# A change to a kernel

A Trainium2 kernel in raw Bass. Each change is traced through the code before it is run; then its result is given, and at the end why.

## The inputs

From the reference program:

~~~python
D_MODEL = 2048
BATCH = 1
SEQ = 256
DEPTH = 1
CHUNK = 64
Q_BLOCK = 128
N_MEM = 256
EPS = 1e-6
MLA_HEADS = 16
Q_LORA_RANK = 512
KV_LORA_RANK = 512
QK_NOPE_DIM = 128
QK_ROPE_DIM = 64
V_HEAD_DIM = 128
ROPE_BASE = 10000.0
MLA_WIDTH = MLA_HEADS * V_HEAD_DIM
MLSTM_HEADS = 8
MLSTM_QK_DIM = 128
MLSTM_V_DIM = 256
MLSTM_CONV = 4
MLSTM_QK_WIDTH = MLSTM_HEADS * MLSTM_QK_DIM
MLSTM_V_WIDTH = MLSTM_HEADS * MLSTM_V_DIM
CROSS_HEADS = 4
CROSS_HEAD_DIM = 128
CROSS_WIDTH = CROSS_HEADS * CROSS_HEAD_DIM
D_FF = 5632
FFN_CONV = 3
IN_SPLITS = (Q_LORA_RANK, KV_LORA_RANK, QK_ROPE_DIM,
             MLSTM_QK_WIDTH, MLSTM_QK_WIDTH, MLSTM_V_WIDTH, MLSTM_HEADS, MLSTM_HEADS, MLSTM_V_WIDTH,
             D_MODEL, D_MODEL)
IN_WIDTH = (Q_LORA_RANK + KV_LORA_RANK + QK_ROPE_DIM + 2 * MLSTM_QK_WIDTH + MLSTM_V_WIDTH
            + 2 * MLSTM_HEADS + MLSTM_V_WIDTH + 2 * D_MODEL)
kernel_name = "hybrid_mla_mlstm_gated_streaming_layer"
~~~

The reference program's inputs, by name, type and shape:

~~~text
x: float32 [1, 256, 2048]
mem: float32 [1, 256, 2048]
positions: int32 [1, 256]
g_mix: float32 [1, 2048]
w_in: float32 [1, 2048, 11344]
g_qa: float32 [1, 512]
w_qb: float32 [1, 512, 3072]
g_kva: float32 [1, 512]
w_kvb: float32 [1, 512, 4096]
g_qn_nope: float32 [1, 128]
g_qn_pe: float32 [1, 64]
g_kn_nope: float32 [1, 128]
g_kn_pe: float32 [1, 64]
conv_qk: float32 [1, 4, 2048]
b_if: float32 [1, 16]
g_hnorm: float32 [1, 8, 256]
p_a: float32 [1, 2048, 2048]
p_b: float32 [1, 2048, 2048]
w_out: float32 [1, 2048, 2048]
g_cross: float32 [1, 2048]
g_mem: float32 [1, 2048]
wq_c: float32 [1, 2048, 512]
wk_c: float32 [1, 2048, 512]
wv_c: float32 [1, 2048, 512]
g_cq: float32 [1, 128]
g_ck: float32 [1, 128]
wo_c: float32 [1, 512, 2048]
g_ffn: float32 [1, 2048]
w_up: float32 [1, 2048, 11264]
conv_ffn: float32 [1, 3, 11264]
b_conv_ffn: float32 [1, 11264]
w_down: float32 [1, 5632, 2048]
~~~

## The kernel

This version passes the check below. Parts that the changes do not touch are left out, as marked.

~~~python
import math
import numpy as np
from contextlib import ExitStack
import concourse.bass as bass
from concourse import mybir
F32 = mybir.dt.float32
F32R = mybir.dt.float32r
BF16 = mybir.dt.bfloat16
I32 = mybir.dt.int32
ALU = mybir.AluOpType
ACT = mybir.ActivationFunctionType
AX_X = mybir.AxisListType.X
P = 128
D = 2048
T = 256
# ... lines 16 to 23 left out
NOPE, ROPE = 128, 64
# ... lines 25 to 30 left out
D_FF = 5632
FC = D_FF // P
CHUNK = 64
BLK = 512
NBLK = D // BLK
KPB = KC // 2
SLOTS = 4
# ... lines 38 to 46 left out
MBLOCKS = 7
MFORM = ({2: 0, 6: 1}, {2: 0, 4: 2, 6: 1}, {2: 3, 6: 4}, {2: 3, 4: 5, 6: 4}) + ({3: 6, 6: 7},) * 3
MFAST = [sorted(forms) for forms in MFORM]
MFIRST = [sum(len(at) for at in MFAST[:b]) for b in range(MBLOCKS + 1)]
MSUMS = MFIRST[MBLOCKS]
MFORMS = 8
G_GB = G_MERGE + MBLOCKS * 2 * KPB
# ... lines 54 to 68 left out
G_WO = G_CV + KPB
G_UP = G_WO + NBLK * 2
UP_ITER = D_FF // BLK
# ... lines 72 to 78 stand in the diff
    plain = [q for q in range(QN) if q not in fast]
    return [fast.pop(0) if p in at else plain.pop(0) for p in range(QN)]
ORDER = [_order(at) for at in FAST_AT]
FAST = [(j, p, ORDER[j][p] // 2 - 1) for j in range(2) for p in FAST_AT[j]]
G_END = G_DOWN + FC * 2
N5, N7, N6, N3 = (slice(i * P, (i + 1) * P) for i in range(4))
# ... lines 85 to 104 left out
def build(nc, x, x_t, mem, mem_by_feature, positions, cols_d, mats_d, stream, out):
    ctx = ExitStack()
    with ctx:
        def sb(name, shape, dt=F32):
            return ctx.enter_context(nc.sbuf_tensor(name, shape, dt))
        made = {}
        def sem(name):
            if name not in made:
                made[name] = ctx.enter_context(nc.semaphore(name))
            return made[name]
# ... lines 115 to 122 left out
        cols = sb("cols", [P, NCOLS])
        mats = sb("mats", [P, 5 * P])
        ident, rot = mats[:, 0:P], mats[:, P:2 * P]
        mean_nope, mean_pe, tri = mats[:, 2 * P:3 * P], mats[:, 3 * P:4 * P], mats[:, 4 * P:5 * P]
        tiny = sb("tiny", [P, 64])
        a_tok = sb("a_tok", [P, TT, 8])
        e_tok = sb("e_tok", [P, TT, 8])
        nr = region("n_rc", 8192, [("n_hi_c", [P, 2, BLK], F32R), ("n_sum_c", [P, 2, BLK], F32)],
                    [("n_pad_c", [P, 2, BLK], F32), ("n_lo_c", [P, 2, BLK], F32R)],
                    [("wn_hi", [P, 2, BLK], F32R), ("wn_sum", [P, 2, BLK], F32)],
# ... lines 133 to 138 stand in the diff
        ur = region("u_ru", KC * 2 * T * 4, [("u", [P, KC, 2, T], F32R)],
                    [("u_hi", [P, 4, BLK], F32R), ("h_hi_b", [P, 12, 2, T], F32R)],
                    [("wu_pad", [P, 4096], F32), ("wu_sum", [P, 4, BLK], F32), ("wu_hi", [P, 4, BLK], F32R)],
                    [("wu_pad2", [P, 4096], F32), ("wu_lo", [P, 4, BLK], F32R)])
        wu_sum, wu_hi, wu_lo = (ur[n] for n in ("wu_sum", "wu_hi", "wu_lo"))
        u, u_hi, h_hi_b = (ur[n] for n in ("u", "u_hi", "h_hi_b"))
        rb = region("rb_rc", 2 * 32768,
# ... lines 146 to 156 left out
                    [("h_lo", [P, FC, T], F32R), ("n_hi", [P, 7, BLK], F32R), ("n_lo_b", [P, 3, BLK], F32R)])
        nu_hi, nu_sum, pb, gsum, nu_lo = (rb[n] for n in ("nu_hi", "nu_sum", "pb", "gsum", "nu_lo"))
        y_a, y_b, qa_t, kv_t, mem_t = rb["y_a"], rb["y_b"], rb["qa_t"], rb["kv_t"], rb["mem_t"]
        m_st, mem_tok, mem_raw, ck, cv, cq, c_sq, c_p, c_pt, h_ff, h_lo, n_hi, n_sum_b, n_lo_b = (
            rb[n] for n in ("m_st", "mem_tok", "mem_raw", "ck", "cv", "cq", "c_sq", "c_p", "c_pt", "h_ff", "h_lo", "n_hi",
# ... lines 162 to 164 left out
        zz = region(
# ... lines 166 to 169 left out
            [("v_aug", [P, TT, ML_HEADS, DV1], F32), ("qk", [P, 16, T], F32),
             ("kpe", [P, 2, T], F32R), ("ncm", [8, T], F32), ("cos_g", [P, TT, ROPE], F32),
             ("sin_g", [P, TT, ROPE], F32),
             ("gq", [P, 2, T], F32), ("gk", [P, 2, T], F32), ("gp", [P, T], F32),
# ... lines 174 to 190 left out
            [("x_pad", [P, 4096], F32), ("yc", [P, 4, 2, T], F32R), ("x_pad2", [P, 2048], F32),
             ("x_tok", [P, TT, D], F32), ("x_sq", [P, TT, BLK], F32)],
            [("wn_pad", [P, 13312], F32), ("wn_raw", [P, 2, T], F32)],
# ... lines 194 to 200 stand in the diff
            zz[n] for n in ("x0_t", "x0_tok", "lat_tok", "kpx", "zi8", "zf8", "g8a", "g8b", "v_aug", "qk", "kpe",
                            "ncm", "cos_g", "sin_g", "gq", "gk", "gp", "gpe", "q_tok", "k_tok", "pe_parts", "pe_tok",
                            "v_pair", "pr", "prt", "r0_bc",
                            "sig", "k_st", "w_ml", "w_ml_hi", "v_st", "junk", "v_low", "w_low", "hn", "mg_t", "nm_hi", "nm_sum", "pa", "n_raw", "um_sum", "um_hi", "nm_lo", "um_lo", "x_sq", "yc",
                            "x_tok", "wn_raw", "ua", "ub", "xa", "xb", "u_sum", "r_diag", "r_bc", "n_sum_a",
                            "h_hi_c", "u_lo", "h_hi_a", "n_lo_a"))
# ... lines 207 to 216 left out
            return a.rearrange("p (t g) -> p t g", t=TT)
        def heads(a):
            return a.rearrange("p t (h d) -> p t h d", h=2)
# ... lines 220 to 229 stand in the diff
        def n_low(i):
            return n_lo_a[:, i, :] if i < 4 else n_lo_b[:, i - 4, :] if i < 7 else n_lo_c[:, i - 7, :]
        def n_high(i):
            return n_hi[:, i, :] if i < 7 else n_hi_c[:, i - 7, :]
        def n_homes(i, home):
            high, total, low, first = ((n_hi, n_sum_a, n_lo_a, 0), (n_hi, n_sum_b, n_lo_b, 4),
                                       (n_hi_c, n_sum_c, n_lo_c, 7))[home]
            at = bass.ds(i - first, 1)
            return high[:, bass.ds(i, 1) if home < 2 else at, :], total[:, at, :], low[:, at, :]
# ... lines 239 to 244 left out
        def m_fast(n):
            b, p = n // KPB, n % KPB
            return MFIRST[b] + MFAST[b].index(p) if b < MBLOCKS and p in MFAST[b] else None
# ... lines 248 to 251 left out
        def col(name, i=0, rows=slice(0, P)):
            c = COLS[name] + i
            return cols[rows, c:c + 1]
        def pair_rows(it):
            return bass.ds(2 * it, 2) if not isinstance(it, int) else slice(2 * it, 2 * it + 2)
# ... lines 257 to 266 left out
        def _(sp):
# ... lines 268 to 279 left out
            for g in (2, 3):
                x_rows(2 * g, 2 * g + 2).then_inc(sem(f"xt_landed{g}"), 16)
                sp.dma_start(w_raw[:, g, :], stream[g]).then_inc(landed[g], 16)
            for g in range(SLOTS):
                sp.wait_ge(lo_made, g + 1)
                x_rows(2 * (SLOTS + g), 2 * (SLOTS + g) + 2).then_inc(landed[g], 16)
                sp.dma_start(w_raw[:, g, :], stream[SLOTS + g]).then_inc(landed[g], 16)
            sp.dma_start(x0_tok[:, 0, :], x[0:P, :]).then_inc(sem("x_landed0"), 16)
            for g in range(SLOTS):
                sp.wait_ge(lo_made, SLOTS + g + 1)
                sp.dma_start(w_raw[:, g, :], stream[2 * SLOTS + g]).then_inc(landed[g], 16)
            sp.dma_start(x0_tok[:, 1, :], x[P:2 * P, :]).then_inc(sem("x_landed1"), 16)
            turns = G_END // SLOTS - 3
            with sp.Fori(0, turns) as j:
                for g in range(SLOTS):
                    sp.wait_ge(lo_made, SLOTS * j + (2 * SLOTS + g + 1))
                    sp.wait_ge(landed[g], 16)
                    sp.dma_start(w_raw[:, g, :],
                                 stream[bass.ds(SLOTS * j + (3 * SLOTS + g), 1)].rearrange("o p n -> p (o n)")
                                 ).then_inc(landed[g], 16)
            for g in range(G_END - G_END % SLOTS, G_END):
                sp.wait_ge(lo_made, g - SLOTS + 1)
                sp.dma_start(w_raw[:, g % SLOTS, :], stream[g]).then_inc(landed[g % SLOTS], 16)
# ... lines 303 to 311 stand in the diff
        def _(pool):
            pool.wait_ge(landed[3], 48)
            pool.dma_start(mats[:], mats_d).then_inc(sem("consts_landed"), 16)
            pool.dma_start(cols[:], cols_d).then_inc(sem("consts_landed"), 16)
            pool.dma_start(gq[:, 0, :].bitcast(I32), positions.partition_broadcast(P)).then_inc(sem("consts_landed"), 16)
            for h in range(ML_HEADS):
                pool.wait_ge(sem("mla_T"), 3 * h + 2)
# ... lines 319 to 325 left out
            for t in range(TT):
                pool.dma_start(x_tok[:, t, :], x[t * P:(t + 1) * P, :]).then_inc(sem(f"x_again{t}"), 16)
# ... lines 328 to 330 left out
        def _(pe):
            def by_tokens(pos, c, act, kc0, last_kc, banks, half_ready=False):
                s = pos.slot(c)
                for k in range(2):
# ... lines 335 to 341 left out
                    for t in range(TT):
                        a_hi, a_lo = (act[:, kc, half, t * P:(t + 1) * P] for half in (0, 1))
                        b_hi, b_lo = (w[:, s, k * BLK:(k + 1) * BLK] for w in (w_hi, w_lo))
# ... lines 345 to 349 left out
            def feature_tile(o, s, lo, hi, act, kc, first, last):
                a_hi, a_lo = act[:, kc, 0, :], act[:, kc, 1, :]
# ... lines 352 to 354 left out
            def by_features_wide(pos, c, act, kc0, bank):
                s = pos.slot(c)
                pe.wait_ge(lo_made, pos.n(c) + 1)
                def pair(k, kc):
                    for m in range(4):
                        lo = k * BLK + m * P
# ... lines 361 to 378 left out
            def spread(diag, bank):
                for t in range(TT):
                    mm = pe.matmul(ps[:, bank, t * P:(t + 1) * P], mean_nope, diag[:, t, :], start=True, stop=True,
                                   skip_group_check=True)
# ... lines 383 to 399 left out
            for c in range(KPB):
# ... lines 401 to 405 left out
                if c == 4:
# ... lines 407 to 409 left out
                    pe.matmul(ps[0:ROPE, ATT + 1, T:2 * T], rot[0:ROPE, 0:ROPE], kpx[:, 1, :], start=True, stop=True,
                              skip_group_check=True).then_inc(sem("kp_rot"), 1)
# ... lines 412 to 414 left out
            for c in range(KPB):
# ... lines 416 to 424 left out
                if c == 2:
                    pe.wait_ge(sem("rope_g"), 2)
                    for i in range(2):
                        for t in range(TT):
                            at = (2 * i + t) * ROPE
# ... lines 430 to 435 left out
            def mla_pass(pos, it, filler):
                def fill(i):
                    if filler == "qk":
                        by_features_wide(pos, 4 + i, u, 2 * i, GEMM)
                    else:
                        by_tokens(pos, 4 + i, u, 2 * i, KC - 1, GEMM if filler == "v" else GEMM + 2)
                def tokens(c, act, kc0, bank, width):
                    sl = pos.slot(c)
                    pe.wait_ge(lo_made, pos.n(c) + 1)
                    for k in range(2):
                        kc = kc0 + k
                        for t in range(TT):
                            a_hi, a_lo = (act[:, kc, half, t * P:(t + 1) * P] for half in (0, 1))
                            b_hi, b_lo = (w[:, sl, k * BLK:k * BLK + width] for w in (w_hi, w_lo))
                            o = ps[:, bank + t, 0:width]
                            pe.matmul(o, a_hi, b_hi, start=(kc == 0), stop=False)
                            pe.matmul(o, a_hi, b_lo, start=False, stop=False)
                            mm = pe.matmul(o, a_lo, b_hi, start=False, stop=(kc == LC - 1))
# ... lines 454 to 458 left out
                    pe.wait_ge(sem("ya_lo"), it)
                tokens(2, kv_t, 0, A2, BLK)
# ... lines 461 to 473 stand in the diff
                        mm = pe.transpose(ps[:, A1, h * T + t * P:h * T + (t + 1) * P],
                                          pe_parts[:, t, h, :, :].rearrange("p a d -> p (a d)"), ident)
                mm.then_inc(sem("mla_T"), 1)
# ... lines 477 to 481 left out
                mm.then_inc(sem("mla_T"), 1)
                fill(3)
                scores, probs_t = (A3, A1), (A0, A2)
                pe.wait_ge(sem("gq_made"), 2 * it + 2)
                pe.wait_ge(sem("gk_made"), it + 1)
                pe.wait_ge(sem("kpe_made"), 6)
                def score(h, t):
                    return ps[:, scores[h], t * P:t * P + (t + 1) * P], slice(t * P, (t + 1) * P), slice(0, (t + 1) * P)
                def rotated(h, t):
                    o, q, keys = score(h, t)
                    pe.matmul(o, gpe[:, h, q], kpe[:, 0, keys], start=False, stop=False, skip_group_check=True)
                    return pe.matmul(o, gpe[:, h, q], kpe[:, 1, keys], start=False, stop=True, skip_group_check=True)
                for h in range(2):
                    for t in range(TT):
                        o, q, keys = score(h, t)
                        pe.matmul(o, gq[:, h, q], gk[:, h, keys], start=(t == 0), stop=False, skip_group_check=True)
                for h in range(2):
                    o, q, keys = score(h, 0)
                    pe.matmul(o, gpe[:, h, q].bitcast(F32), gp[:, keys], start=False, stop=True, skip_group_check=True)
# ... lines 501 to 513 left out
                for h in range(2):
                    o = ps[:, A3, h * T:(h + 1) * T]
                    pe.matmul(o, v_pair[:, 0, h, :], prt[:, h, 0:T], start=(h == 0), stop=False,
                              skip_group_check=True)
# ... lines 518 to 525 left out
            def mlstm_pass(pos, j, bank):
                by_tokens(pos, 0, u, 0, KC - 1, bank)
                pe.wait_ge(sem("kv_staged"), 2 * j + 2)
                for i in range(2):
                    q_all = qk[:, bass.ds(2 * j + i, 1), :]
                    q_late = qk[:, bass.ds(2 * j + i, 1), P:T]
                    pe.matmul(ps[:, ATT + i, 0:T], k_st[:, i, 0:P], q_all, start=True, stop=True,
                              skip_group_check=True)
                    mm = pe.matmul(ps[:, ATT + i, T:T + P], k_st[:, i, P:T], q_late, start=True, stop=True,
                                   skip_group_check=True)
                mm.then_inc(sem("ml_scored"), 1)
                for c in (1, 2, 3):
                    by_tokens(pos, c, u, 2 * c, KC - 1, bank)
                pe.wait_ge(sem("ml_p"), 2 * j + 2)
                for i in range(2):
                    for o, d, t, first, last in ((2 * i, 0, 0, True, True), (2 * i + 1, P, 0, True, False),
# ... lines 542 to 545 left out
                        pe.matmul(weigh, w_high, v_high, start=first, stop=False)
                        pe.matmul(weigh, w_high, v_rest, start=False, stop=False)
                        mm = pe.matmul(weigh, w_rest, v_high, start=False, stop=last)
                mm.then_inc(sem("ml_num"), 1)
                for c in (4, 5, 6, 7):
                    by_tokens(pos, c, u, 2 * c, KC - 1, bank)
                pe.wait_ge(sem("yb_tok"), 4 * j + 4)
                for i in range(2):
                    for half in range(2):
                        for t in range(TT):
                            mm = pe.transpose(ps[:, ATT + 2 + i, half * T + t * P:half * T + (t + 1) * P],
                                              hn[:, i, t, half * P:(half + 1) * P], ident)
# ... lines 558 to 567 stand in the diff
                e1, e5, e6, e7 = (ps[:, extra(b), :] for b in range(4))
                early, late = slice(0, P), slice(P, T)
                left, right = slice(0, BLK), slice(BLK, 2 * BLK)
                def weights(s, at):
                    return w_hi[:, s, at], w_lo[:, s, at]
                pe.wait_ge(lo_made, g + 1)
                three(e1, *act_part(0, early), *weights(s0, right), begin, end).then_inc(w_used, 1)
                pe.wait_ge(lo_made, g + 2)
                three(c11, *act_part(1, early), *weights(s1, left), False, False)
                pe.wait_ge(sem("n_low"), form_no + 1)
                three(c12, *form(N3), *weights(s1, right), False, False).then_inc(w_used, 1)
                pe.wait_ge(sem("u_low"), 2 * done + 1)
                three(e5, *form(N5), *sums(0), begin, end)
                three(e7, *form(N7), *sums(1), begin, end)
                pe.wait_ge(sem("u_low"), 2 * done + 2)
                three(e6, *form(N6), *sums(2), begin, end)
                three(c21, *act_part(1, late), *sums(3), False, False).then_inc(sem("fast_done"), 1)
# ... lines 585 to 592 left out
            def merge_plain(b, p):
                g = G_MERGE + 2 * (KPB * b + p)
                for k in range(2):
                    pe.wait_ge(lo_made, g + k + 1)
                    for t in range(TT):
                        rows = slice(t * P, (t + 1) * P)
                        a_hi, a_lo = (m_acts[b][:, 2 * p + k, half, rows] for half in range(2))
                        for n in range(2):
                            at = slice(n * BLK, (n + 1) * BLK)
# ... lines 602 to 604 left out
            def merge_fast(b, p):
                i = MFORM[b][p]
                hi, raw, lo = m_form(i)
# ... lines 608 to 611 left out
            for b in range(MBLOCKS):
                for p in range(KPB):
                    if p == 0 and b:
                        pe.wait_ge(sem("extras_read"), 5 * b)
# ... lines 616 to 628 left out
            pe.wait_ge(sem("extras_read"), 5 * MBLOCKS)
            for c in range(KPB):
                if c == 4:
                    pe.wait_ge(sem("mg_parts"), MBLOCKS)
# ... lines 633 to 660 left out
            def wide_plain(p):
                g = G_WIDE + 2 * p
                for k in range(2):
                    pe.wait_ge(lo_made, g + k + 1)
                    for t in range(TT):
                        a_hi, a_lo = (mg_t[:, 2 * p + k, half, t * P:(t + 1) * P] for half in range(2))
                        for n in range(2):
                            at = slice(n * BLK, (n + 1) * BLK)
# ... lines 669 to 696 left out
            pe.wait_ge(sem("extras_read"), 5 * MBLOCKS + 5)
# ... lines 698 to 736 left out
            for h in range(CROSS_HEADS):
                pe.wait_ge(sem("c_pt_ready"), h + 1)
                o = ps[:, GEMM + 2 + h // 2, (h % 2) * T:(h % 2 + 1) * T]
                for sl in range(TT):
                    mm = pe.matmul(o, cv[:, sl, h * P:(h + 1) * P], c_pt[:, h, sl, :], start=(sl == 0), stop=(sl == 1),
                                   skip_group_check=True)
# ... lines 743 to 753 left out
            def up_pass(pos, first):
                for c in range(KPB):
                    if first:
                        pe.wait_ge(sem("x2_lo"), max(KPB, 2 * (c + 1)))
                    by_features_wide(pos, c, u, 2 * c, GEMM)
                    if first and c == 1:
                        block_T("x2", NBLK - 1, 2 * (NBLK - 1))
                    if first and c == 5:
                        pe.wait_ge(sem("r_diag"), 2 * TT)
                        spread(r_diag, ATT)
                if first:
                    pe.wait_ge(sem("r_bc"), 2)
                for c in range(KPB):
                    by_features_wide(pos, KPB + c, u, 2 * c, GEMM + 4)
# ... lines 768 to 777 stand in the diff
                    pe.wait_ge(lo_made, g + k + 1)
                    for t in range(TT):
                        for n in range(2):
                            mm = down_products((g + k) % SLOTS, ORDER[j][p], k, t, n, 4 * j + 2 * t + n,
                                               first=(p == 0 and k == 0), last=(j == 0 and p == QN - 1 and k == 1))
                    mm.then_inc(w_used, 1)
            def down_fast(j, p):
                q, done = ORDER[j][p], [(a, b) for a, b, c in FAST].index((j, p))
                i = q // 2 - 1
                fast_pair(G_DOWN + 2 * (QN * j + p), WSUMS + done, WFORMS + i,
                          lambda k, rows: (h_high(q)[:, k, rows], h_lo[:, 2 * q + k, rows]),
                          lambda part: (n_high(i)[:, part], n_low(i)[:, part]), lambda m: (u_hi[:, m, :], u_lo[:, m, :]),
                          lambda c: 4 * j + c, lambda c: 4 * (1 - j) + c, p == FAST_AT[j][0], p == FAST_AT[j][-1])
            for j in range(2):
                for p in range(QN):
                    if j == 0:
                        if p == 0:
                            pe.wait_ge(sem("up_sum"), 2 * UP_ITER - 1)
                        if p == FAST_AT[0][0]:
                            pe.wait_ge(sem("up_sum"), 2 * UP_ITER)
                        pe.wait_ge(sem("h_low"), p + 1)
                    elif p == 0:
                        pe.wait_ge(sem("extras_read"), 5 * MBLOCKS + 10)
                    elif p == FAST_AT[1][0]:
                        pe.wait_ge(sem("half_made"), 1)
                    if p in FAST_AT[j]:
                        down_fast(j, p)
                    elif j == 0 or p < QN - 1:
# ... lines 806 to 814 stand in the diff
            def split(pos, c):
                if pos.per == 0 and pos.base + c + SLOTS >= G_END:
# ... lines 817 to 820 left out
                act.activation(w_hi[:, s, :], w_raw[:, s, :], ACT.Copy).then_inc(hi_made, 1)
# ... lines 822 to 830 left out
            def block_hi(pre, n, bank, gain):
                for b in range(2):
                    act.wait_ge(sem(pre + "_T"), 2 * n + b + 1)
                    for k in range(2):
                        kc = 4 * n + 2 * b + k
                        act.activation(u[:, kc, 0, :], ps[:, bank + b, k * T:(k + 1) * T], ACT.Copy,
                                       scale=col(gain, kc)).then_inc(sem(pre + "_hi"), 1)
            def block_squares(pre, n, at):
                cols_n = slice(n * BLK, (n + 1) * BLK)
# ... lines 840 to 979 left out
            def mla_pass(pos, it, filler):
# ... lines 981 to 993 left out
                act.wait_ge(sem("ms_made"), 3 * it + 3)
                act.activation(y[:, :, 4:6], m[:, :, 4:6], ACT.Ln).then_inc(sem("rms_ln"), 1)
# ... lines 996 to 1009 stand in the diff
                split(pos, 7)
                scores = (ATT + 3, ATT + 1)
# ... lines 1012 to 1045 left out
            def sigmoid_block(bank):
                for t in range(TT):
                    act.activation(sig[:, t, :], ps[:, bank + t, :], ACT.Sigmoid, scale=r_x0[:, t:t + 1]).then_inc(sem("sig_made"), 1)
# ... lines 1049 to 1103 left out
            def fast_high(g, done, total, highs):
# ... lines 1105 to 1107 left out
                act.activation(w_hi[:, s, BLK:2 * BLK], w_raw[:, s, BLK:2 * BLK], ACT.Copy).then_inc(hi_made, 1)
                act.wait_ge(landed[s + 1], Pos(g + 1).landed(0))
                act.wait_ge(w_used, g + 1 - SLOTS + 1)
                act.activation(w_hi[:, s + 1, :], w_raw[:, s + 1, :], ACT.Copy).then_inc(hi_made, 1)
# ... lines 1112 to 1117 left out
            def merge_form_high(i):
                hi, total, lo = m_form(i)
                act.wait_ge(sem("n_sums"), 5 * i + 5)
                act.activation(hi, total, ACT.Copy).then_inc(sem("n_high"), 1)
# ... lines 1122 to 1127 left out
            for n in range(MBLOCKS * KPB):
                b, p = n // KPB, n % KPB
                if p == MFAST[b][-1]:
                    act.wait_ge(sem("fast_done"), MFIRST[b + 1])
                    act.activation(um_sum[:, 0, :], ps[:, m_bank(b + 1, 0), :], ACT.Copy).then_inc(sem("extras_read"), 1)
# ... lines 1133 to 1178 left out
            for p in range(KPB):
                if p == WFAST[-1]:
                    act.wait_ge(sem("fast_done"), WSUMS)
                    act.activation(wu_sum[:, 0, :], ps[:, WEXTRA[0], :], ACT.Copy).then_inc(sem("extras_read"), 1)
# ... lines 1183 to 1195 left out
            def tok_squares(pre, bank):
                act.activation(c_sq[:], ps[:, bank:bank + 2, :], ACT.Square).then_inc(sem("c_sqd"), 1)
# ... lines 1198 to 1266 left out
            def up_low(j, half, xs):
                act.activation(xs[:], ps[:, 4 * half:4 * half + 4, T:2 * T], ACT.Copy).then_inc(sem("up_low"), 1)
            def up_first(j, half, xs, dst):
                act.wait_ge(sem("up_x"), 2 * j + (half + 1))
                for m in range(4):
                    at = 16 * j + (half * FC * 4 + 4 * m)
                    act.activation(dst[:, m, :], xs[:, m, :], ACT.Identity, scale=dcol("conv_ffn", at + 2),
                                   bias=dcol("conv_ffn", at + 3)).then_inc(sem("up_first"), 1)
            def up_pass(pos, j, first, forms=None):
                for c in range(KPB):
# ... lines 1277 to 1279 left out
                    if c == 0 and not first:
# ... lines 1281 to 1283 left out
                    if first and c == 0:
                        act.wait_ge(sem("norm_mv"), 3)
                        act.activation(tiny[:, 4:6], tiny[:, 2:4], ACT.Sqrt).then_inc(sem("norm_rt"), 1)
                    if first and c == 1:
                        block_hi("x2", NBLK - 1, 2 * (NBLK - 1), "g_ffn")
                    if first and c == 5:
# ... lines 1290 to 1300 left out
            def forms_high(i):
                act.wait_ge(sem("n_sums"), 4 * i + (5 * WFORMS + 4))
                high, total, low = n_homes(i, i_home)
# ... lines 1304 to 1310 stand in the diff
            stage(0)
            stage(1)
            i_home = 0
            with act.Fori(0, 4) as j:
                up_pass(Pos(G_UP + 2 * UP_PER, j, UP_PER), j + 2, False, j)
            i_home = 1
# ... lines 1317 to 1324 stand in the diff
                s = g % SLOTS
                if p not in FAST_AT[j]:
                    for k in range(2):
                        act.wait_ge(landed[s + k], Pos(g + k).landed(0))
                        act.wait_ge(w_used, g + k - SLOTS + 1)
                        act.activation(w_hi[:, s + k, :], w_raw[:, s + k, :], ACT.Copy).then_inc(hi_made, 1)
                    return
                fast_high(g, WSUMS + [(a, b) for a, b, c in FAST].index((j, p)), u_sum, u_hi)
# ... lines 1333 to 1346 stand in the diff
        def _(dve):
            TTo, TS, STT = dve.tensor_tensor, dve.tensor_scalar, dve.scalar_tensor_tensor
# ... lines 1349 to 1354 left out
            def split(pos, c):
                if pos.per == 0 and pos.base + c + SLOTS >= G_END:
# ... lines 1357 to 1359 left out
                TTo(w_lo[:, s, :], w_raw[:, s, :], w_hi[:, s, :].bitcast(F32), ALU.subtract).then_inc(lo_made, 1)
# ... lines 1361 to 1365 left out
            def block_lo(pre, n, bank, gain):
                for b in range(2):
                    dve.wait_ge(sem(pre + "_hi"), 4 * n + 2 * b + 2)
                    for k in range(2):
                        kc = 4 * n + 2 * b + k
                        STT(u[:, kc, 1, :], ps[:, bank + b, k * T:(k + 1) * T], col(gain, kc),
# ... lines 1372 to 1456 left out
            for c in range(KPB):
                split(pos, G_KV + c)
                if c == 1:
# ... lines 1460 to 1464 left out
                    TS(zf8[:], zf8[:], col("b_f", 0, slice(0, 8)), None, ALU.add).then_inc(sem("f_made"), 1)
# ... lines 1466 to 1529 left out
            def mla_pass(pos, it, taps=None):
# ... lines 1531 to 1536 left out
                def inverse_root(lo, hi, k):
                    TTo(r[:, :, lo:hi], y[:, :, lo:hi], y[:, :, lo:hi], ALU.mult).then_inc(rp, 1)
                    dve.wait_ge(rp, n + k)
                    STT(r[:, :, lo:hi], r[:, :, lo:hi], -0.5, m[:, :, lo:hi], ALU.mult, ALU.mult).then_inc(rp, 1)
                    dve.wait_ge(rp, n + k + 1)
                    STT(r[:, :, lo:hi], r[:, :, lo:hi], 1.5, y[:, :, lo:hi], ALU.add, ALU.mult).then_inc(rp, 1)
# ... lines 1543 to 1578 left out
                dve.wait_ge(sem("mla_T"), 3 * it + 3)
# ... lines 1580 to 1739 left out
            def extra_sums(block, extra, total):
                e1, e5, e6, e7 = (ps[:, extra(b), :] for b in range(4))
                c11, c12, c21, c22 = (total[:, b, :] for b in range(4))
                read = sem("extras_read")
# ... lines 1744 to 1752 left out
            def merge_form_sums(i):
                b = (0, 0, 1, 2, 2, 3, 4, 4)[i]
                act_t, q = m_acts[b], [p for p in MFAST[b] if MFORM[b][p] == i][0]
                hi, dst, lo = m_form(i)
# ... lines 1757 to 1773 left out
            def merge_form_low(i):
                hi, total, lo = m_form(i)
                dve.wait_ge(sem("n_high"), i + 1)
                TTo(lo, total, hi.bitcast(F32), ALU.subtract).then_inc(sem("n_low"), 1)
            def part(tensor, n):
                return tensor[:, n // 2, :, n % 2, :]
            def merge_main(b):
                dst = (pa[:, 0], pa[:, 1], pb[:, 0], pb[:, 1], gsum[:], gsum[:], gsum[:])[b]
                dve.wait_ge(w_used, G_MERGE + 2 * KPB * (b + 1))
                for t in range(TT):
                    main = ps[:, m_bank(b, 2 * t):m_bank(b, 2 * t) + 2, :]
# ... lines 1785 to 1789 left out
            def gate_b(n):
                dve.wait_ge(sem("sgb_made"), TT * (n + 1))
                step(TTo(part(pb, n), part(pb, n), gsum[:, :, 0, :], ALU.mult))
                TTo(part(pb, n), part(pb, n), part(pa, n), ALU.add).then_inc(sem("mg_made"), 1)
# ... lines 1794 to 1843 left out
            def x1_add(n):
                dve.wait_ge(w_used, G_WOUTS[n] + KPB)
                for t in range(TT):
                    if n == 0:
                        dve.wait_ge(sem(f"x_again{t}"), 16)
                    xs = x_tok[:, t, n * BLK:(n + 1) * BLK]
                    TTo(xs, ps[:, wout_bank(n) + t, :], xs, ALU.add).then_inc(sem("x1_made"), 1)
# ... lines 1851 to 1911 left out
            for n in range(2):
                for t in range(TT):
                    xs = x_tok[:, t, (2 + n) * BLK:(3 + n) * BLK]
                    TTo(xs, ps[:, WMAIN[2 * t + n], :], xs, ALU.add).then_inc(sem("x1_made"), 1)
# ... lines 1916 to 1974 left out
            for n in range(NBLK):
# ... lines 1976 to 1978 left out
                for t in range(TT):
                    xs = x_tok[:, t, n * BLK:(n + 1) * BLK]
                    TTo(xs, ps[:, 2 * n + t, :], xs, ALU.add).then_inc(sem("x2_made"), 1)
# ... lines 1982 to 1994 left out
            def up_sum(j, half, xs):
                dve.wait_ge(sem("up_low"), 2 * j + (half + 1))
                TTo(xs[:], ps[:, 4 * half:4 * half + 4, 0:T], xs[:], ALU.add).then_inc(sem("up_sum"), 1)
            def up_scale(j, half, xs):
                dve.wait_ge(sem("r_bc"), 2)
                dve.wait_ge(sem("up_sum"), 2 * j + (half + 1))
                TTo(xs[:], xs[:], r_bc[:].broadcast_to([P, 4, T]), ALU.mult).then_inc(sem("up_x"), 1)
# ... lines 2002 to 2009 left out
            def up_gate(j):
                rows = bass.ds(4 * j, 4) if not isinstance(j, int) else slice(4 * j, 4 * j + 4)
                dve.wait_ge(sem("up_taps"), 16 * j + 16)
                dve.wait_ge(sem("up_silu"), j + 1)
                TTo(h_ff[:, rows, :], ua[:], ub[:], ALU.mult).then_inc(sem("h_made"), 1)
# ... lines 2015 to 2042 left out
            def form_sums(i):
                dve.wait_ge(sem("h_made"), i + 2)
                h1, h2 = (h_ff[:, bass.ds(4 * i + 4 + k, 1), :].rearrange("p o t -> p (o t)") for k in range(2))
                dst = n_homes(i, i_home)[1].rearrange("p o t -> p (o t)")
                early, late = slice(0, P), slice(P, T)
# ... lines 2048 to 2057 left out
            def stage(p):
                q = ORDER[0][p]
                dve.wait_ge(sem("h_high"), p + 1)
                TTo(h_pair(h_lo, q), h_pair(h_ff, q), h_high(q).bitcast(F32), ALU.subtract).then_inc(sem("h_low"), 1)
            up_pass(Pos(G_UP), 0, True)
            up_pass(Pos(G_UP + UP_PER), 1, False)
            stage(0)
            stage(1)
            i_home = 0
            with dve.Fori(0, 4) as j:
                up_pass(Pos(G_UP + 2 * UP_PER, j, UP_PER), j + 2, False, j)
            i_home = 1
# ... lines 2070 to 2077 stand in the diff
                    done = [(a, b) for a, b, c in FAST].index((n // QN, n % QN))
                    if n >= QN:
                        dve.wait_ge(sem("half_sums"), 1)
                    fast_sums(G_DOWN + 2 * n, WSUMS + done, u_sum)
            def down_split(n):
                g, j, p = G_DOWN + 2 * n, n // QN, n % QN
                s = g % SLOTS
                if p not in FAST_AT[j]:
                    for k in range(2):
                        dve.wait_ge(hi_made, g + k + 1)
                        TTo(w_lo[:, s + k, :], w_raw[:, s + k, :], w_hi[:, s + k, :].bitcast(F32), ALU.subtract
                            ).then_inc(lo_made, 1)
                    return
                fast_lows(g, WSUMS + [(a, b) for a, b, c in FAST].index((j, p)), u_sum, u_hi, u_lo)
            def down_extras(j):
                extra_sums(MBLOCKS + 1 + j, lambda c: 4 * (1 - j) + c, u_sum)
                xs = x_tok[:, :, 1024 * j:1024 * (j + 1)]
                TTo(xs, xs, u_sum[:].rearrange("p (t n) c -> p t (n c)", t=TT), ALU.add).then_inc(sem("half_sums"), 1)
            for n in range(2 * QN):
                if n == 0:
# ... lines 2098 to 2114 stand in the diff
                    dve.wait_ge(sem("half_sums"), 1)
                    xs = x_tok[:, :, 0:1024]
# ... lines 2117 to 2126 stand in the diff
    at = np.cumsum([0, 512, 512, 64, 1024, 1024, 2048, 8, 8, 2048, 2048, 2048])
    qa0, kv0, kp0, q0, k0, v0, i0, f0, o0, ga0, gb0 = (int(a) for a in at[:-1])
    chunks = []
    def block(w, n0, width=BLK, rows=None):
# ... lines 2131 to 2142 left out
    fill = [q0 + BLK, k0, k0 + BLK] + [v0 + n * BLK for n in range(4)] + [o0]
    block(w_in, q0)
    for pair in range(PAIRS):
# ... lines 2146 to 2150 left out
        block(w_in, fill[pair])
# ... lines 2152 to 2156 left out
        both = np.concatenate([w[:, n0:n0 + BLK], v[:, m0:m0 + BLK]], 1)
# ... lines 2158 to 2222 left out
    for h in range(2):
        for a in range(ROPE // 2):
            lo, hi = h * ROPE + a, h * ROPE + a + ROPE // 2
# ... lines 2226 to 2248 left out
~~~

## The check

Each version is built for the chip and then run in the instruction-level simulator with its race detector on. The run must end, and the outputs must be finite and agree with the reference within bounds. A version can fail by a data race, a semaphore race, a deadlock, NaN or inf, wrong values, a read of memory that it has not written, or a refusal by the build. The simulator fills memory that was never written with NaN and refuses most reads of bytes that still belong to an earlier tile. The race detector takes semaphore waits and drains, with what follows from them, as order. Queue order serves between TensorE's matmuls and transposes, except in the row-tile case below; on another engine it does not order a compute instruction's write after an earlier compute instruction's read, whatever the distance. It also counts as data races, when nothing orders them, two engines on one PSUM bank and 32-partition quadrant, reads included; two matmuls from different row tiles of one tiling mode into one bank and quadrant; and two Pool instructions in which different Q7 cores both read or both write the same 16 partitions, the cores being counted from each operand's start partition. A wait on an engine's compute instruction covers its earlier compute instructions. Most reads of SBUF or PSUM bytes last written under another tensor's name are refused, padding included.

## Change 1, to the kernel above

~~~diff
--- before.py
+++ after.py
@@ -72,7 +72,9 @@
 UP_PER = 2 * KPB
 G_DOWN = G_UP + UP_ITER * UP_PER
 QN = FC // 2
-FAST_AT = ((4, 7, 10, 13, 15, 17, 19), (3, 5, 7, 9, 11, 13, 15, 17, 19))
+FAST_AT = ((4, 7, 10, 12, 14, 16, 18, 20), (3, 5, 7, 9, 11, 13, 15, 17, 19))
+STAGED = {0: (5, 6), 1: (7, 8), 2: (9,), 3: (10, 11), 4: (12,), 5: (13,), 6: (14,), 7: (15, 16), 9: (17, 18),
+          11: (19, 20), 13: (21,)}
 FORMS = max(len(at) for at in FAST_AT)
 def _order(at):
     fast = [2 * i for i in range(1, len(at) + 1)]
@@ -133,6 +135,7 @@
                     [("wn_pad_c", [P, 2, BLK], F32), ("wn_lo", [P, 2, BLK], F32R)])
         n_hi_c, n_sum_c, n_lo_c = nr["n_hi_c"], nr["n_sum_c"], nr["n_lo_c"]
         wn_hi, wn_sum, wn_lo = nr["wn_hi"], nr["wn_sum"], nr["wn_lo"]
+        h_hi_d = sb("h_hi_d", [P, 2, 2, T], F32R)
         w_raw = sb("w_raw", [P, SLOTS, 1024])
         w_hi = sb("w_hi", [P, SLOTS, 1024], F32R)
         w_lo = sb("w_lo", [P, SLOTS, 1024], F32R)
@@ -194,7 +197,7 @@
             [("ua", [P, 4, T], F32), ("ub", [P, 4, T], F32), ("xa", [P, 4, T], F32), ("xb", [P, 4, T], F32)],
             [("dpad", [P, 4096], F32), ("u_sum", [P, 4, BLK], F32), ("r_diag", [P, TT, P], F32),
              ("r_bc", [P, 1, T], F32), ("dpad2", [P, 1024 + 512 + 4096], F32), ("n_sum_a", [P, 4, BLK], F32)],
-            [("h_hi_c", [P, 8, 2, T], F32R), ("u_lo", [P, 4, BLK], F32R), ("dpad3", [P, 512], F32),
+            [("h_hi_c", [P, 5, 2, T], F32R), ("dpad5", [P, 1536], F32), ("u_lo", [P, 4, BLK], F32R), ("dpad3", [P, 512], F32),
              ("h_hi_a", [P, 3, 2, T], F32R), ("dpad4", [P, 4096], F32), ("n_lo_a", [P, 4, BLK], F32R)])
         (x0_t, x0_tok, lat_tok, kpx, zi8, zf8, g8a, g8b, v_aug, qk, kpe, ncm, cos_g, sin_g, gq, gk, gp, gpe, q_tok,
          k_tok, pe_parts, pe_tok, v_pair, pr, prt, r0_bc, sig, k_st, w_ml, w_ml_hi, v_st, junk, v_low, w_low, hn, mg_t, nm_hi, nm_sum, pa, n_raw, um_sum, um_hi, nm_lo, um_lo, x_sq, yc, x_tok, wn_raw, ua, ub, xa, xb, u_sum, r_diag, r_bc, n_sum_a, h_hi_c, u_lo, h_hi_a, n_lo_a) = (
@@ -220,10 +223,11 @@
         ps = ctx.enter_context(nc.psum_tensor("ps", [P, 8, BLK], F32))
         GEMM, ATT = 0, 4
         LAT_T = (GEMM + 2, ATT + 2)
-        STORES = [(bank, (bank % 4) // 2, (2 * (bank // 4) + bank % 2) * BLK) for bank in range(4, 8)]
+        STORES = [(bank, (bank % 4) // 2, (2 * (bank // 4) + bank % 2) * BLK, lo, hi)
+                  for bank, lo, hi in ((4, 0, BLK), (5, 0, BLK), (6, 0, BLK), (7, 0, BLK // 2), (7, BLK // 2, BLK))]
         def h_high(q):
             p = ORDER[0].index(q)
-            home, first = (h_hi_a, 0) if p < 3 else (h_hi_b, 3) if p < 15 else (h_hi_c, 15)
+            home, first = (h_hi_a, 0) if p < 3 else (h_hi_d, 3) if p < 5 else (h_hi_b, 5) if p < 17 else (h_hi_c, 17)
             return home[:, p - first, :, :]
         def h_pair(tensor, q):
             return tensor[:, 2 * q:2 * q + 2, :]
@@ -303,9 +307,9 @@
             sp.wait_ge(sem("half_made"), 1)
             for t in range(TT):
                 sp.dma_start(out[t * P:(t + 1) * P, 0:1024], x_tok[:, t, 0:1024]).then_inc(sem("stored"), 16)
-            for i, (bank, t, at) in enumerate(STORES):
+            for i, (bank, t, at, lo, hi) in enumerate(STORES):
                 sp.wait_ge(sem("out_made"), i + 1)
-                sp.dma_start(out[t * P:(t + 1) * P, at:at + BLK], x_tok[:, t, at:at + BLK]
+                sp.dma_start(out[t * P:(t + 1) * P, at + lo:at + hi], x_tok[:, t, at + lo:at + hi]
                              ).then_inc(sem("stored"), 16)
             sp.wait_ge(sem("stored"), 16 * (TT + len(STORES)))
         @block.gpsimd
@@ -461,13 +465,13 @@
                 tokens(3, kv_t, 2, A2, BLK)
                 pe.wait_ge(sem("z_made"), it + 1 if filler == "qk" else 4)
                 fill(0)
+                fill(1)
+                fill(2)
                 pe.wait_ge(sem("mla_tok"), 4 * it + 1)
                 for h in range(2):
                     for t in range(TT):
                         mm = pe.transpose(ps[:, A0, h * T + t * P:h * T + (t + 1) * P], q_tok[:, t, h, :], ident)
                 mm.then_inc(sem("mla_T"), 1)
-                fill(1)
-                fill(2)
                 pe.wait_ge(sem("pe_split"), 2 * it + 2)
                 for h in range(2):
                     for t in range(TT):
@@ -558,10 +562,10 @@
                     mm.then_inc(sem("yb_T"), 1)
             for j in range(NBLK):
                 mlstm_pass(Pos(G_ML + j * KPB), j, GEMM + 2 * (j % 2))
-            def three(o, a_hi, a_lo, b_hi, b_lo, first, last):
-                pe.matmul(o, a_hi, b_hi, start=first, stop=False)
-                pe.matmul(o, a_hi, b_lo, start=False, stop=False)
-                return pe.matmul(o, a_lo, b_hi, start=False, stop=last)
+            def three(o, a_hi, a_lo, b_hi, b_lo, first, last, skip=False):
+                pe.matmul(o, a_hi, b_hi, start=first, stop=False, skip_group_check=skip)
+                pe.matmul(o, a_hi, b_lo, start=False, stop=False, skip_group_check=skip)
+                return pe.matmul(o, a_lo, b_hi, start=False, stop=last, skip_group_check=skip)
             def fast_pair(g, done, form_no, act_part, form, sums, main, extra, begin, end):
                 s0, s1 = g % SLOTS, (g + 1) % SLOTS
                 c11, c12, c21 = (ps[:, main(b), :] for b in range(3))
@@ -768,10 +772,10 @@
             up_pass(Pos(G_UP), True)
             with pe.Fori(0, UP_ITER - 1) as j:
                 up_pass(Pos(G_UP + UP_PER, j, UP_PER), False)
-            def down_products(s, q, k, t, n, bank, first=False, last=False):
-                rows, at = slice(t * P, (t + 1) * P), slice(n * BLK, (n + 1) * BLK)
-                return three(ps[:, bank, :], h_high(q)[:, k, rows], h_lo[:, 2 * q + k, rows],
-                             w_hi[:, s, at], w_lo[:, s, at], first, last)
+            def down_products(s, q, k, t, n, bank, first=False, last=False, lo=0, hi=BLK, skip=False):
+                rows, at = slice(t * P, (t + 1) * P), slice(n * BLK + lo, n * BLK + hi)
+                return three(ps[:, bank, lo:hi], h_high(q)[:, k, rows], h_lo[:, 2 * q + k, rows],
+                             w_hi[:, s, at], w_lo[:, s, at], first, last, skip)
             def down_plain(j, p):
                 g = G_DOWN + 2 * (QN * j + p)
                 for k in range(2):
@@ -806,9 +810,10 @@
                         down_plain(j, p)
             for k in range(2):
                 pe.wait_ge(lo_made, G_END - 1 + k)
-            for bank, t, at in STORES:
+            for bank, t, at, lo, hi in STORES:
                 for k in range(2):
-                    mm = down_products((G_END - 2 + k) % SLOTS, ORDER[1][QN - 1], k, t, bank % 2, bank, last=(k == 1))
+                    mm = down_products((G_END - 2 + k) % SLOTS, ORDER[1][QN - 1], k, t, bank % 2, bank,
+                                       last=(k == 1), lo=lo, hi=hi, skip=(lo > 0))
                 mm.then_inc(sem("bank_done"), 1)
         @block.scalar
         def _(act):
@@ -996,14 +1001,14 @@
                 act.wait_ge(sem("rms_ln"), 2 * it + 2)
                 act.activation(y[:, :, 4:6], y[:, :, 4:6], ACT.Exp, scale=-0.5).then_inc(sem("rms_y"), 1)
                 split(pos, 4)
-                act.wait_ge(sem("mla_T"), 3 * it + 1)
-                act.activation(gq[:].rearrange("p h t -> p (h t)"), ps[:, ATT, :], ACT.Copy).then_inc(sem("gq_made"), 1)
                 act.wait_ge(sem("mla_tok"), 4 * it + 3)
                 act.activation(pe_n.bitcast(F32R), pe_tok[:], ACT.Copy).then_inc(sem("pe_split"), 1)
                 split(pos, 5)
                 if isinstance(it, int) and it < 4:
                     conv_first(it)
                 split(pos, 6)
+                act.wait_ge(sem("mla_T"), 3 * it + 1)
+                act.activation(gq[:].rearrange("p h t -> p (h t)"), ps[:, ATT, :], ACT.Copy).then_inc(sem("gq_made"), 1)
                 act.wait_ge(sem("mla_T"), 3 * it + 2)
                 act.activation(gpe[:], ps[:, ATT + 1, :].rearrange("p (h t) -> p h t", h=2), ACT.Copy
                                ).then_inc(sem("gq_made"), 1)
@@ -1304,7 +1309,7 @@
                 act.activation(high, total, ACT.Copy).then_inc(sem("n_high"), 1)
             def stage(p):
                 q = ORDER[0][p]
-                act.wait_ge(sem("h_made"), q // 2 + 1 if p < 15 else UP_ITER)
+                act.wait_ge(sem("h_made"), q // 2 + 1 if p < 17 else UP_ITER)
                 act.activation(h_high(q), h_pair(h_ff, q), ACT.Copy).then_inc(sem("h_high"), 1)
             up_pass(Pos(G_UP), 0, True)
             up_pass(Pos(G_UP + UP_PER), 1, False)
@@ -1317,8 +1322,10 @@
             with act.Fori(0, 3) as j:
                 up_pass(Pos(G_UP + 6 * UP_PER, j, UP_PER), j + 6, False, j + 4)
             i_home = 2
+            stage(2)
+            stage(3)
             up_pass(Pos(G_UP + 9 * UP_PER), 9, False, 7)
-            stage(2)
+            stage(4)
             up_pass(Pos(G_UP + 10 * UP_PER), 10, False, 8)
             def down_split(n):
                 g, j, p = G_DOWN + 2 * n, n // QN, n % QN
@@ -1333,14 +1340,14 @@
             for n in range(2 * QN):
                 if n == 0:
                     up_low(UP_ITER - 1, 1, xb)
-                if n + 3 < QN:
+                for p in STAGED.get(n, ()):
                     act.wait_ge(w_used, G_DOWN)
-                    stage(n + 3)
+                    stage(p)
                 if n + 2 < 2 * QN:
                     down_split(n + 2)
                 if n == 3:
                     up_first(UP_ITER - 1, 1, xb, ub)
-                if n % QN == FAST_AT[n // QN][-1] + 1:
+                if n % QN == QN - 2:
                     act.wait_ge(sem("fast_done"), WSUMS + (len(FAST_AT[0]) if n < QN else len(FAST)))
                     act.activation(u_sum[:, 0, :], ps[:, 4 * (1 - n // QN), :], ACT.Copy).then_inc(sem("extras_read"), 1)
         @block.vector
@@ -2070,8 +2077,10 @@
             with dve.Fori(0, 3) as j:
                 up_pass(Pos(G_UP + 6 * UP_PER, j, UP_PER), j + 6, False, j + 4)
             i_home = 2
+            stage(2)
+            stage(3)
             up_pass(Pos(G_UP + 9 * UP_PER), 9, False, 7)
-            stage(2)
+            stage(4)
             up_pass(Pos(G_UP + 10 * UP_PER), 10, False, 8)
             def down_sums(n):
                 if n % QN in FAST_AT[n // QN]:
@@ -2098,17 +2107,17 @@
                     up_sum(UP_ITER - 1, 1, xb)
                 if n + 2 < 2 * QN:
                     down_sums(n + 2)
-                if n + 3 < QN:
-                    stage(n + 3)
+                for p in STAGED.get(n, ()):
+                    stage(p)
                 if n + 2 < 2 * QN:
                     down_split(n + 2)
                 if n == 0:
                     up_scale(UP_ITER - 1, 1, xb)
-                if n in (4, 7):
+                if n in (4, 6):
                     up_tap(1 if n == 4 else 0, UP_ITER - 1, 1, xb, ub)
-                if n == 10:
+                if n == 7:
                     up_gate(UP_ITER - 1)
-                if n % QN == FAST_AT[n // QN][-1] + 1:
+                if n % QN == QN - 2:
                     down_extras(n // QN)
                 if n == QN:
                     dve.wait_ge(w_used, G_DOWN + 2 * QN)
@@ -2117,10 +2126,10 @@
                     TTo(xs, xs, ps[:, 0:4, :].rearrange("p (t n) c -> p t (n c)", t=TT), ALU.add
                         ).then_inc(sem("half_made"), 1)
             dve.wait_ge(sem("half_sums"), 2)
-            for i, (bank, t, at) in enumerate(STORES):
+            for i, (bank, t, at, lo, hi) in enumerate(STORES):
                 dve.wait_ge(sem("bank_done"), i + 1)
-                xs = x_tok[:, t, at:at + BLK]
-                TTo(xs, ps[:, bank, :], xs, ALU.add).then_inc(sem("out_made"), 1)
+                xs = x_tok[:, t, at + lo:at + hi]
+                TTo(xs, ps[:, bank, lo:hi], xs, ALU.add).then_inc(sem("out_made"), 1)
 def lay_out(i):
     f = np.float32
     w_in = np.asarray(i["w_in"])[0]
~~~

### Trace

1. Hunks in diff order.
 - `FAST_AT[0]` gets 8 positions, 20 the last. `STAGED` names the stages for each `n`.
 - New tensor `h_hi_d`, 2·2·256·4 = 4096 bytes per partition.
 - `h_hi_c` goes from 8 to 5 entries, plus `dpad5`.
 - `STORES` gets five entries, bank 7 in two halves. `h_high` has new homes.
 - SP: five stores with column bounds.
 - PE `mla_pass`: the `q_tok` transposes go behind `fill(1)` and `fill(2)`.
 - `three` and `down_products` get `skip`, `lo`, `hi`.
 - PE tail: five groups and five `bank_done` increments.
 - Act: the `gq` copy goes behind `split(pos, 6)`. Stage thresholds, stage places and the extras test change.
 - DVE: stages, taps, gate, extras test and the final adds change.

2. Order tables. `QN` = 22. Fast `q` for j=0 are 2,4,...,16, so `ORDER[0]` is 0,1,3,5,2,7,9,4,11,13,6,15,8,17,10,18,12,19,14,20,16,21. All 22 pairs occur once. `FORMS` stays 9, since `FAST_AT[1]` is unchanged. `FAST` has 17 entries, and the indices passed to `fast_pair`, `fast_high`, `fast_sums` and `fast_lows` come from that list.

3. Homes. p 0..2 use `h_hi_a`, 3..4 `h_hi_d`, 5..16 twelve entries of `h_hi_b`, and 17..21 five entries of `h_hi_c`. Every index is in bounds. `h_hi_c` is 10240 bytes and `dpad5` 6144, in sum 16384 as before, so `u_lo`, `h_hi_a` and `n_lo_a` keep their offsets. Does `h_hi_d` fit? The whole SBUF total cannot be formed: `NCOLS`, lines 115 to 122 and parts of `zz` are left out. This stays a small open risk.

4. Is `h_hi_b` written over `u` too early? It shares bytes with `u`. Its first stage, 5, runs at n=0 behind `act.wait_ge(w_used, G_DOWN)`, when PE has finished the up passes. Stages 2, 3 and 4 run before that but use `h_hi_a` and `h_hi_d`. Closed by that wait.

5. Is `h_hi_c` written over `ua`, `ub`, `xa` too early? Stage 17 runs at n=9 and waits `h_made` ≥ `UP_ITER` = 11. The eleventh increment is `up_gate(UP_ITER - 1)` at DVE n=7, after the taps at 4 and 6. DVE reaches n=7 without stage 17, because stages 15 and 16 have q 18 and 12 and need `h_made` 10 and 7. No cycle, and the overwrite is ordered.

6. Stage counts. Both engines stage 0,1,2,...,21 in rising order, so `h_high` ≥ p+1 and `h_low` ≥ p+1 match. Trips: n=0 gives 5 and 6; n=7 gives 15 and 16; n=13 gives 21. PE at pair n needs stage n, and `down_split(n + 2)` needs PE through pair n. Stage n is always issued at or before trip n. Stage 4 (q=2) follows form 0, whose sums belong to up pass 2; `form_sums(i)` reads only rows 4i+4 and 4i+5, the even pairs. If `h_lo` shares bytes with `h_ff`, the chain `n_sums`, Act, `h_high` orders the overwrite.

7. Extras. The test is now n % 22 = 20, the same trip as the old 19+1. For j=0 the last fast pair is 20 itself. Act waits `fast_done` ≥ `WSUMS` + 8, which includes pair 20, and PE can finish that pair: its splits were made at n=18. `u_sum` is free then, since PE's pair 20 waited `u_low`. PE's `extras_read` wait at j=1, p=0 comes at pair 22, after the DVE extras of n=20. No cycle. The next user of `u_sum` waits `half_sums` ≥ 1.

8. MLA move. PE now does `fill(1)` and `fill(2)` on chunks 5 and 6, then the transposes. Act does `split(pos, 5)` and `split(pos, 6)` before it waits `mla_T` ≥ 3·it+1, so on Act no cycle arises. The `mla_T` increments keep their order. `gq_made` still reaches 2·it+2 before PE's scores. DVE lines 1543 to 1578 are left out, so whether DVE waits for the first transpose before its split 6 is not visible; the last visible DVE wait is `mla_T` ≥ 3·it+3. Nothing printed fails.

9. The PE tail. `STORES` gives (4,0,512), (5,0,512), (6,0,512), (7,0,256), (7,256,512). For i=3 PE issues k=0 and k=1 into `ps[:, 7, 0:256]`, three matmuls each, and the last increments `bank_done` to 4. With no wait, PE goes on to i=4: six matmuls into `ps[:, 7, 256:512]`, all 128 partitions, then `bank_done` 5.

10. DVE tail. For i=3 it executes `dve.wait_ge(sem("bank_done"), 4)` and then `TTo(xs, ps[:, bank, lo:hi], xs, ALU.add)`, reading `ps[:, 7, 0:256]`. Does anything hold PE's second half of bank 7 until this read ends, or hold the read until the second half ends? The PE loop has no `wait_ge` after `pe.wait_ge(lo_made, G_END - 1 + k)`, and DVE waits only for 4, not 5. Neither direction is ordered.

11. Do the disjoint columns save it? 256 fp32 columns are half of one 2 KiB bank, so both halves lie in bank 7, across the same four quadrants. The Trainium skill's PSUM page says a TensorE write and a VectorE read in one bank and quadrant at once collide even at disjoint columns, and tells authors to guard by bank and quadrant, not by address. The check counts the pair as a data race. Before the change, bank 7 had one group, and `bank_done` 4 came after its last matmul, so the read had the bank to itself. Banks 4, 5 and 6 still do.

12. The rest of the tail. In `x_tok`, bank 7 maps to t=1, columns 1536..1791 and 1792..2047. SP stores each half after `out_made` 4 or 5, and the final count is 16·(2+5) = 112, which matches seven stores. The accumulation bits stay set for both halves since no start flag intervenes, so the arithmetic is sound. The second half's `skip=True` bypasses the group check after the first half's stop. Whether the builder accepts a stop on half a bank is not shown.

13. Weighing. Staging, aliases and extras close. The MLA move rests partly on unseen lines, and space and the group check are small risks. The certain fault is in steps 9 to 11: on every schedule, PE's writes to the second half of bank 7 and DVE's read of the first half have no order. The forecast is a data race on PSUM bank 7 at the end of the kernel.

Verdict before the run: it fails with a data race (chance of passing: 4 in 100).

### Result

The version failed with a data race.

~~~text
PsumBankConflict: PSUM bank conflict (core 0): DVE READ(ps) and the earlier PE WRITE(ps) both use PSUM bank 7, partitions 0-31, and nothing orders them: the earlier instruction is PE instruction #8541 and engine DVE is only synchronized with PE instructions through #8535.
Prior Instruction I-6828 :  PE Matmult out=[dt.float32@ps_set+3840:[[4096, 128], [1, 256]]] in=[dt.float32r@w_hi_set+1792:[[4096, 128], [1, 256]], dt.float32r@h_lo_set+11136:[[11264, 128], [1, 128]]] start_tensor_calc=False stop_tensor_calc=True tile_size=(128, 128) tile_position=(0, 0)  update:S[bank_done]++1
Current Instruction I-13354 : DVE TensorTensor wait:S[bank_done]>=4 out=[dt.float32@x_tok_set+3584:[[4096, 128], [1, 256]]] in=[dt.float32@ps_set+3584:[[4096, 128], [1, 256]], dt.float32@x_tok_set+3584:[[4096, 128], [1, 256]]] op=AluOpType.add  update:S[out_made]++1
~~~

## Trying a fix

Steps 9 to 11 found it: the PE write at `ps` offset 3840 is the fifth group, the last of its six matmuls being #8541. DVE's read at 3584, waiting `bank_done` 4, covers PE only through #8535. Both bank 7 reads need count 5.

~~~diff
--- before.py
+++ after.py
@@ -2128,5 +2128,5 @@
             dve.wait_ge(sem("half_sums"), 2)
             for i, (bank, t, at, lo, hi) in enumerate(STORES):
-                dve.wait_ge(sem("bank_done"), i + 1)
+                dve.wait_ge(sem("bank_done"), len(STORES) if bank == 7 else i + 1)
                 xs = x_tok[:, t, at + lo:at + hi]
                 TTo(xs, ps[:, bank, lo:hi], xs, ALU.add).then_inc(sem("out_made"), 1)
~~~

DVE now waits for counts 1, 2, 3, 5 and 5, so both reads of bank 7 follow PE's last matmul. PE waits for nothing of DVE in this tail, so no cycle arises, and the five `out_made` increments and both half stores stay. Banks 4 to 6 are unaffected. What remains is a fault behind this one, in the last add, the stores or the output values; the trace gives no sign of one. Chance of passing: 94 in 100.

The patched version passed the check.

The patched version passed the check; it was not run on a chip. The run confirms that waiting for `bank_done` 5 before either read of bank 7 closes the reported race, and that no later fault was hidden behind it. The patch cures the fault. It gives up the overlap of the first half's add with PE's second half, while the two adds, the two half stores and PE's order stay.

## Why change 1 failed

The rule comes from the PSUM page of the Trainium skill: PSUM is guarded by bank and quadrant, not by address.

A chip would be harmed where the accesses overlap: that page measures such a pair as `PSUM_COLLISION`, status 1004, and colliding readers mostly get wrong data. This kernel on a chip: not run.

The trace in hindsight. The forecast of the failure was right, and steps 9 to 11 decided it. Step 3 left the space for `h_hi_d` open, and step 12 left open whether the builder accepts a stop on half a bank. The failing version was built and reached the reported read, so both doubts are settled. Step 8 rested partly on left-out DVE lines; the report comes from the end of the kernel, so the run got past every `mla_pass` without a deadlock. Step 6 left the `h_lo` and `h_ff` aliasing conditional. The patched version keeps those stages as the change made them and passed with outputs within bounds, so the order there holds in the check, whether or not the bytes are shared.

To carry over. When one engine reads or writes a part of a PSUM bank and another engine uses a different part of it, as when a bank is drained by column halves, check that the two accesses are ordered or share no 32-partition quadrant of that bank; disjoint columns do not separate them.
